# A change to a kernel

A Trainium2 kernel in Tile for eight cores. Each change is traced through the code before it is run; then its result is given, and at the end why.

## The inputs

From the reference program:

~~~python
D_MODEL = 1024
BATCH = 1
SEQ = 1024
DEPTH = 2
HEAD_DIM = 64
BLOCK = 128
WINDOW = 128
GRID_W = 64
A_HEADS = 6
A_KV_HEADS = 2
B_HEADS = 6
B_KV_HEADS = 2
C_HEADS = 6
C_V_DIM = 2 * HEAD_DIM
X_HEADS = 4
MEM_LEN = 256
REL_HEADS = 6
REL_BUCKETS = 32
REL_MAX_DIST = 128
ROPE_THETA = 10000.0
EPS = 1e-6
NEG_INF = -1e30
N_EVEN = (DEPTH + 1) // 2
N_ODD = DEPTH // 2
EVEN_MIX = (A_HEADS + B_HEADS + X_HEADS) * HEAD_DIM
ODD_MIX = C_HEADS * C_V_DIM + X_HEADS * HEAD_DIM
EVEN_SPLITS = (A_HEADS * HEAD_DIM, A_KV_HEADS * HEAD_DIM, A_KV_HEADS * HEAD_DIM,
               B_HEADS * HEAD_DIM, B_KV_HEADS * HEAD_DIM, B_KV_HEADS * HEAD_DIM,
               X_HEADS * HEAD_DIM, EVEN_MIX)
ODD_SPLITS = (C_HEADS * HEAD_DIM, C_HEADS * HEAD_DIM, C_HEADS * HEAD_DIM, C_HEADS * HEAD_DIM,
              C_HEADS * C_V_DIM, X_HEADS * HEAD_DIM, ODD_MIX)
EVEN_IN = sum(EVEN_SPLITS)
ODD_IN = sum(ODD_SPLITS)
kernel_name = "hybrid_window_axial_diff_encoder"
def setup_float32(seed: int = 0) -> dict:
    key = jax.random.key(0)
    ks = jax.random.split(key, 21)
    f32 = jnp.float32
    nrm = lambda k, shape, s: jax.random.normal(k, shape, f32) * s
    gain = lambda k, shape: 1.0 + 0.02 * jax.random.normal(k, shape, f32)
    dinv = D_MODEL ** -0.5
    return {
        "x": nrm(ks[0], (BATCH, SEQ, D_MODEL), 1.0),
        "mem": nrm(ks[1], (BATCH, MEM_LEN, D_MODEL), 1.0),
        "rel_bias": nrm(ks[2], (REL_BUCKETS, REL_HEADS), 0.5),
        "mem_norm": gain(ks[3], (D_MODEL,)),
        "final_norm": gain(ks[4], (D_MODEL,)),
        "even_norm": gain(ks[5], (N_EVEN, D_MODEL)),
        "even_w_in": nrm(ks[6], (N_EVEN, D_MODEL, EVEN_IN), dinv),
        "even_sink": nrm(ks[7], (N_EVEN, A_HEADS), 1.0),
        "even_q_norm": gain(ks[8], (N_EVEN, HEAD_DIM)),
        "even_k_norm": gain(ks[9], (N_EVEN, HEAD_DIM)),
        "even_w_mem_kv": nrm(ks[10], (N_EVEN, D_MODEL, 2 * X_HEADS * HEAD_DIM), dinv),
        "even_w_out": nrm(ks[11], (N_EVEN, EVEN_MIX, D_MODEL), EVEN_MIX ** -0.5),
        "odd_norm": gain(ks[12], (N_ODD, D_MODEL)),
        "odd_w_in": nrm(ks[13], (N_ODD, D_MODEL, ODD_IN), dinv),
        "odd_lambda_q1": nrm(ks[14], (N_ODD, HEAD_DIM), 0.1),
        "odd_lambda_k1": nrm(ks[15], (N_ODD, HEAD_DIM), 0.1),
        "odd_lambda_q2": nrm(ks[16], (N_ODD, HEAD_DIM), 0.1),
        "odd_lambda_k2": nrm(ks[17], (N_ODD, HEAD_DIM), 0.1),
        "odd_subln": gain(ks[18], (N_ODD, C_V_DIM)),
        "odd_w_mem_kv": nrm(ks[19], (N_ODD, D_MODEL, 2 * X_HEADS * HEAD_DIM), dinv),
        "odd_w_out": nrm(ks[20], (N_ODD, ODD_MIX, D_MODEL), ODD_MIX ** -0.5),
    }
def setup_float32(seed=0):
    import zlib
    import numpy as np
    out = dict(_drawn_inputs(seed))
    spreads = {}
    factors = {'mem_norm': 8.0,
     'final_norm': 23.778,
     'even_norm': 8.0,
     'even_sink': 8.0,
     'even_q_norm': 8.0,
     'even_k_norm': 8.0,
     'odd_norm': 4.071,
     'odd_lambda_q1': 200.0,
     'odd_subln': 200.0}
    for name, (base, spread) in spreads.items():
        noise = np.random.default_rng([zlib.crc32(name.encode()), seed]).standard_normal(out[name].shape)
        drawn = base * np.exp(spread * noise) if base else spread * noise
        out[name] = __import__('jax').numpy.asarray(drawn.astype(out[name].dtype))
    for name, factor in factors.items():
        out[name] = (out[name] * factor).astype(out[name].dtype)
    return out
def setup_inputs():
    return {k: jnp.asarray(v).astype(jnp.bfloat16) for k, v in setup_float32(0).items()}
~~~

## The kernel

This version passes the check below. Parts that the changes do not touch are left out, as marked.

~~~python
import math
from contextlib import ExitStack
import ml_dtypes
import numpy as np
import concourse.bass as bass
from concourse import mybir
from concourse.libnrt import PhysicalAddress, get_dma_mask_from_physical, logical_to_physical_core_id
F32 = mybir.dt.float32
BF16 = mybir.dt.bfloat16
F16 = mybir.dt.float16
ALU = mybir.AluOpType
ACTF = mybir.ActivationFunctionType
AX = mybir.AxisListType
PSUM = bass.MemoryType.PSUM
DRAM = bass.MemoryType.DRAM
NEG = -1e30
EPS = 1e-6
GROUPS = [list(range(8))]
LAM_INIT = 0.8 - 0.6 * math.exp(-0.3)
LINE = 2560
WL = 1664
def input_shard_spec():
    c8 = ("core_a", "core_b", "hbm")
    return {
        "x": (None, c8, None),
        "even_w_mem_kv": (None, None, c8),
        "odd_w_mem_kv": (None, None, c8),
    }
def _bucket(rel):
    n = np.abs(rel)
    nf = np.maximum(n, 1).astype(np.float32)
    large = 8 + (
        np.log(nf / np.float32(8)) / np.float32(math.log(16.0)) * np.float32(8)
    ).astype(np.int32)
    large = np.minimum(large, 15)
    return np.where(rel > 0, 16, 0) + np.where(n < 8, n, large)
def _onehot():
    m = np.zeros((33, LINE), np.float32)
    for x in range(2048):
        m[int(_bucket(np.array(1023 - x))), x] = 1.0
    for x in range(2048, 2560):
        rel = 255 - (x - 2048)
        row = int(_bucket(np.array(rel))) if abs(rel) <= 128 else 32
        m[row, x] = 1.0
    return m.astype(ml_dtypes.bfloat16)
def _rope():
    inv = 1.0 / (10000.0 ** (np.arange(0, 32, 2, dtype=np.float32) / 32))
    t = np.arange(1024)
    ang = np.concatenate(
        [(t // 64).astype(np.float32)[:, None] * inv, (t % 64).astype(np.float32)[:, None] * inv], -1
    )
    c, s = np.cos(ang).reshape(1024, 2, 1, 16), np.sin(ang).reshape(1024, 2, 1, 16)
    c = np.repeat(c, 2, axis=2).reshape(1024, 64)
    s = np.repeat(s, 2, axis=2).reshape(1024, 64)
    return np.concatenate([c, s], -1).astype(np.float32)
def chip_of(arm):
    rank = arm.logical % 8
    return rank, [
        PhysicalAddress.from_phys(logical_to_physical_core_id(arm.logical - rank + q, 0)) for q in range(8)
    ]
def kernel(tc, ins, outs):
    nc = tc.nc
    ET = mybir.EngineType
    with tc.manual_schedule(engines={ET.PE, ET.Activation, ET.DVE, ET.Pool, ET.SP}):
        _body(tc, nc, ins, outs[0])
def _body(tc, nc, ins, out):
    V, S, T, G = nc.vector, nc.scalar, nc.tensor, nc.gpsimd
    P = 128
    oh_d = nc.inline_tensor(_onehot(), "onehot_c")
# ... lines 70 to 75 left out
    vt_d = nc.inline_tensor(vt, "valid_c")
    with ExitStack() as es:
        cp = es.enter_context(tc.tile_pool(name="cp", bufs=1))
        wp = es.enter_context(tc.tile_pool(name="wp", bufs=2))
        ps_s = es.enter_context(tc.tile_pool(name="ps_s", bufs=2, space=PSUM))
        ps_t = es.enter_context(tc.tile_pool(name="ps_t", bufs=2, space=PSUM))
        ps_o = es.enter_context(tc.tile_pool(name="ps_o", bufs=2, space=PSUM))
        dp = es.enter_context(tc.tile_pool(name="dp", bufs=1, space=DRAM))
        def ctile(shape, dt, name, tag=None):
            return cp.tile(shape, dt, name=name, tag=tag or name)
        def s_tile(shape=(128, 1024)):
            return ps_s.tile(list(shape), F32, name="s", tag="s")
        def t_tile(shape, dt):
            return ps_t.tile(list(shape), dt, name="t", tag="t")
        def o_tile(n=512):
            return ps_o.tile([128, n], F32, name="o", tag="o")
        ld = nc.sync.dma_start
        win = ctile([128, 2, 384], F16, "win", "m5")
        ev = ctile([128, 8, 384], F16, "ev", "eva")
# ... lines 95 to 101 left out
        oh = ctile([33, WL], BF16, "oh", "m1")
        tab = ctile([33, 6], BF16, "tab")
        vtt = ctile([128, 2], F32, "vtt")
        sink = ctile([128, 6], BF16, "sink")
        w0kv = ctile([128, 8, 512], BF16, "w0kv", "t8")
        w0q = ctile([128, 8, 1024], BF16, "w0q", "wq")
        w0g = ctile([128, 8, 1024], BF16, "w0g", "wg")
        mb = ctile([128, 2, 1024], BF16, "mb", "m3")
        wm = ctile([128, 8, 128], BF16, "wm")
        w0d = ins["even_w_in"][0, :, :].rearrange("(k p) c -> p k c", p=128)
        w1d = ins["odd_w_in"][0, :, :].rearrange("(k p) c -> p k c", p=128)
        def ldw(dst, o, src, a, b, step):
            for k in range(0, 8, step):
                ld(out=dst[:, k:k + step, o:o + b - a], in_=src[:, k:k + step, a:b])
        def send(cc, sem, dst, src):
            inc = cc.remote_dma_broadcast_einops(dst, src, remote_sem=sem, repeat="R p f -> S p R f")
            cc.wait_inc(sem, inc, acquire=[dst])
        ld(out=xb[:], in_=ins["x"][0, :, :])
        V.memset(tab[:], NEG)
        warm = ctile([128, 512], F16, "warm", "q32")
        V.memset(warm[:], 0.0)
        S.dma_start(out=idb[:], in_=idb_d[:, :])
        S.dma_start(out=gn[0:8, :], in_=ins["even_norm"][0, :].rearrange("(k p) -> k p", p=128))
        S.dma_start(out=tab[0:32, :], in_=ins["rel_bias"][:, :])
        mhalf = ctile([128, 16], F32, "mhalf")
        G.memset(mhalf[:], -0.5)
        G.dma_start(out=gn[8:16, :], in_=ins["mem_norm"][:].rearrange("(k p) -> k p", p=128))
        G.dma_start(out=idh[:], in_=id_d[:, :])
        G.dma_start(out=gqk[:, 0, :], in_=ins["even_q_norm"][0:1, :].to_broadcast([128, 64]))
        G.dma_start(out=gqk[:, 1, :], in_=ins["even_k_norm"][0:1, :].to_broadcast([128, 64]))
        G.memset(win[:], 0.0)
        ones = ctile([128, 128], F16, "ones")
        G.memset(ones[:], 1.0)
        es0 = es.enter_context(ExitStack())
        cc0 = es0.enter_context(
            tc.collective(replica_groups=GROUPS, shared_outs=[win[:], ev[:], evm[:]], sems=3)
        )
        ld(out=oh[:, 1152:WL], in_=oh_d[:, 2048:LINE])
        ldw(w0kv, 0, w0d, 384, 640, 4)
        pid_s = nc.sync.partition_id()
        ld(out=rope[:].rearrange("p a b -> p (a b)"), in_=rope_d[bass.ds(pid_s * 128, 128), :])
        ldw(w0kv, 256, w0d, 1024, 1280, 4)
        ldw(w0q, 0, w0d, 0, 384, 4)
        ldw(w0q, 768, w0d, 1280, 1536, 4)
        wps = o_tile()
        def warm_pe(n, new=False):
            w = o_tile() if new else wps
            for _ in range(n):
                T.matmul(w[:], ones[:] if new else warm[:, 0:128], wo0[:, 0, 0:512] if new else warm[:], start=True, stop=True)
        def pow_mhalf(dst, src, w):
            G.tensor_tensor(dst, src, mhalf[:, 0:w], op=ALU.pow)
        def rsqrt_mean(dst, ss, n, w):
            V.tensor_scalar(dst, ss, 1.0 / n, EPS, op0=ALU.mult, op1=ALU.add)
            pow_mhalf(dst, dst, w)
        def sumsq(src, dst):
            junk = wp.tile([128, 1024], F16, name="junk", tag="e", bufs=4)
            S.activation(junk[:], src, ACTF.Square, accum_out=dst)
        def copy_out(eng, dst, src):
            if eng is S:
                S.activation(dst, src, ACTF.Copy)
            else:
                eng.tensor_copy(dst, src)
        warm_pe(4)
        ssx = ctile([128, 4], F32, "ssx")
        rx = ctile([128, 4], F32, "rx")
        rx8 = ctile([128, 2], F32, "rx8")
# ... lines 168 to 178 left out
        V.tensor_copy(xT[:], tp[:])
        V.tensor_scalar(rx[:, 0:1], ssx[:, 0:1], 1.0 / 1024, EPS, op0=ALU.mult, op1=ALU.add)
        pow_mhalf(rx[:, 0:1], rx[:, 0:1], 1)
        for k in range(8):
            if k % 3 == 2:
                G.tensor_scalar(hi0[:, k, :], xT[:, k, :], gT[:, k:k + 1], None, op0=ALU.mult)
            else:
                S.activation(hi0[:, k, :], xT[:, k, :], ACTF.Copy, scale=gT[:, k:k + 1])
        line_sb = ctile([6, WL], BF16, "line_sb", "m2")
        line_d = dp.tile([6, 1152], BF16, name="line_d")
        lineA_d = dp.tile([6, 512], BF16, name="lineA_d")
        def bias_line(a, b, n):
            lp = o_tile()
            T.matmul(lp[0:6, 0:b - a], tab[:], oh[:, a:b], start=True, stop=True)
            copy_out(V if n else S, line_sb[:, a:b], lp[0:6, 0:b - a])
            warm_pe(n)
        bias_line(1152, WL, 3)
        ld(out=lineA_d[:], in_=line_sb[:, 1152:WL])
        biasA = ctile([128, 6, 384], BF16, "biasA", "m6")
        lA_ap = lineA_d[:]
        ld(out=biasA[:], in_=bass.AP(lA_ap.tensor, lA_ap.offset, [[1, 128], [512, 6], [1, 384]]))
        ld(out=vtt[:], in_=vt_d[bass.ds(pid_s, 1), :].to_broadcast([128, 2]))
        ld(out=sink[:], in_=ins["even_sink"][0:1, :].to_broadcast([128, 6]))
        for k in range(8):
            V.scalar_tensor_tensor(
                lo0[:, k, :], xT[:, k, :], gT[:, k:k + 1], hi0[:, k, :], op0=ALU.mult, op1=ALU.subtract
            )
        V.tensor_scalar(rx8[:, 0:1], rx[:, 0:1], 0.125, None, op0=ALU.mult)
        V.tensor_scalar(rx8[:, 1:2], rx[:, 0:1], 0.5, None, op0=ALU.mult)
        rt = ctile([128, 2, 2, 64], F32, "rt")
        for qk in (1, 0):
            for cs in range(2):
                V.scalar_tensor_tensor(
                    rt[:, qk, cs, :], rope[:, cs, :], 0.125 if qk == 0 else 1.0, gqk[:, qk, :],
                    op0=ALU.mult, op1=ALU.mult,
                )
        payA = ctile([128, 384], F16, "payA")
        payB = ctile([128, 384], F16, "payB")
        paym = ctile([128, 384], F16, "paym")
        def proj_hi(ps, w, a, b, klo):
            for k in range(8):
                T.matmul(ps[:, 0:b - a], hi0[:, k, :], w[:, k, a:b], start=(k == 0), stop=(k == 7 and klo == 0))
        def proj_lo(ps, w, a, klo):
            for k in range(8):
                T.matmul(ps[:, 0:klo], lo0[:, k, :], w[:, k, a:a + klo], start=False, stop=(k == 7))
        def rope_combine(dst, t1, t2):
            d = dst.rearrange("p h (s t q) -> p (h s) t q", s=2, t=2)
            a = t1.rearrange("p h (s t q) -> p (h s) t q", s=2, t=2)
            b = t2.rearrange("p h (s t q) -> p (h s) t q", s=2, t=2)
            V.tensor_tensor(d[:, :, 0, :], a[:, :, 0, :], b[:, :, 1, :], op=ALU.subtract)
            V.tensor_tensor(d[:, :, 1, :], b[:, :, 0, :], a[:, :, 1, :], op=ALU.add)
        ka = s_tile((128, 512))
        kb = s_tile((128, 512))
        k32 = ctile([128, 2, 64], F32, "k32")
        bk32 = ctile([128, 2, 64], F32, "bk32")
        rk32 = ctile([128, 2, 64], F32, "rk32")
        ssk = ctile([128, 2], F32, "ssk")
        rsk = ctile([128, 2], F32, "rsk")
        kt = ctile([128, 2, 2, 64], F32, "kt")
        kst = ctile([128, 4, 2, 64], F16, "kst")
        def k_T(a, dst):
            tk = t_tile([128, 2, 128], F16)
            for i in range(2):
                T.transpose(tk[:, i, :], kst[:, a + i, :, :].rearrange("p a b -> p (a b)"), idh[:])
            V.tensor_copy(dst, tk[:].rearrange("p a b -> p (a b)"))
        proj_hi(ka, w0kv, 0, 256, 128)
        proj_lo(ka, w0kv, 0, 128)
        S.activation(k32[:], ka[:, 0:128], ACTF.Copy, scale=rx[:, 0:1])
        S.activation(payA[:, 256:384], ka[:, 128:256], ACTF.Copy, scale=rx[:, 0:1])
        V.tensor_copy(kst[:, 0:2, 0, :], k32[:])
        V.tensor_tensor(kst[:, 0:2, 1, :], k32[:], kst[:, 0:2, 0, :], op=ALU.subtract)
        proj_hi(kb, w0kv, 256, 512, 128)
        k_T(0, payA[:, 0:256])
        proj_lo(kb, w0kv, 256, 128)
        for arm in tc.SwitchCoreId([mybir.EngineType.Pool], n=128):
            rank, chip = chip_of(arm)
            arrive = 0
            for d in (-1, 1):
                if 0 <= rank + d < 8:
                    to = chip[rank + d]
                    cc0.remote_dma(
                        win[:, (1 - d) // 2, :], payA[:], remote_sem=cc0.sems[0],
                        pid=to.pnc, routing_id=to.rid,
                        dma_engine_mask=get_dma_mask_from_physical(chip[rank].phys, to.phys),
                    )
                    arrive += get_dma_mask_from_physical(to.phys, chip[rank].phys).bit_count()
            cc0.wait_inc(cc0.sems[0], arrive, acquire=[win[:]])
        V.tensor_copy(w0q[0:1, 0, 384:392], payA[0:1, 0:8])
        ldw(w0q, 384, w0d, 640, 1024, 4)
        S.activation(bk32[:], kb[:, 0:128], ACTF.Copy, scale=rx[:, 0:1])
        ksq = wp.tile([128, 1024], F32, name="ksq", tag="big", bufs=2)
        for h in range(2):
            S.activation(ksq[:, h * 64:h * 64 + 64], bk32[:, h, :], ACTF.Square, accum_out=ssk[:, h:h + 1])
        S.activation(payB[:, 256:384], kb[:, 128:256], ACTF.Copy, scale=rx[:, 0:1])
        for cs in range(2):
            V.tensor_tensor(
                kt[:, cs, :, :], bk32[:], rt[:, 1, cs:cs + 1, :].to_broadcast([128, 2, 64]), op=ALU.mult
            )
        rope_combine(rk32[:], kt[:, 0, :, :], kt[:, 1, :, :])
        rsqrt_mean(rsk[:], ssk[:], 64, 2)
        for h in range(2):
            V.tensor_scalar(kst[:, 2 + h, 0, :], rk32[:, h, :], rsk[:, h:h + 1], None, op0=ALU.mult)
            V.scalar_tensor_tensor(
                kst[:, 2 + h, 1, :], rk32[:, h, :], rsk[:, h:h + 1], kst[:, 2 + h, 0, :],
                op0=ALU.mult, op1=ALU.subtract,
            )
        qa = s_tile((128, 512))
        proj_hi(qa, w0q, 0, 384, 384)
        proj_lo(qa, w0q, 0, 384)
        q32 = ctile([128, 6, 64], F32, "q32", "q32")
        bq32 = ctile([128, 6, 64], F32, "bq32")
        S.activation(q32[:], qa[:, 0:384], ACTF.Copy, scale=rx8[:, 0:1])
        k_T(2, payB[:, 0:256])
        send(cc0, cc0.sems[1], ev[:], payB[:])
        V.tensor_copy(mb[0:1, 0, 0:8], payB[0:1, 0:8])
        for t in range(2):
            ld(out=mb[:, t, :], in_=ins["mem"][0, t * 128:(t + 1) * 128, :])
        ld(out=oh[:, 0:1152], in_=oh_d[:, bass.ds(pid_s * 128, 1152)])
        ldw(w0g, 0, w0d, 1536, 2560, 1)
        ld(out=wm[:, :, 0:64], in_=ins["even_w_mem_kv"][0, :, :].rearrange("(k p) c -> p k c", p=128))
        ld(out=wm[:, :, 64:128], in_=ins["odd_w_mem_kv"][0, :, :].rearrange("(k p) c -> p k c", p=128))
        wo0 = ctile([128, 8, 1024], BF16, "wo0", "wo")
        wo0d = ins["even_w_out"][0, :, :].rearrange("(k p) c -> p k c", p=128)
        ldw(wo0, 0, wo0d, 0, 1024, 1)
        w1kv = [ctile([128, 8, 384], BF16, f"w1kv{i}", f"evo{i}") for i in range(4)]
        for i in range(4):
            ldw(w1kv[i], 0, w1d, 768 + 384 * i, 1152 + 384 * i, 4)
        g1 = ctile([128, 1024], BF16, "g1", "gx")
        ld(out=g1[:], in_=ins["odd_norm"][0:1, :].to_broadcast([128, 1024]))
        lv = ctile([128, 4, 64], BF16, "lv")
        for i, n in enumerate(("odd_lambda_q1", "odd_lambda_k1", "odd_lambda_q2", "odd_lambda_k2")):
            ld(out=lv[:, i, :], in_=ins[n][0:1, :].to_broadcast([128, 64]))
        sub = ctile([128, 128], BF16, "sub")
        ld(out=sub[:], in_=ins["odd_subln"][0:1, :].to_broadcast([128, 128]))
        w1q = ctile([128, 8, 1024], BF16, "w1q", "wq")
        ldw(w1q, 0, w1d, 0, 768, 2)
        ldw(w1q, 768, w1d, 2304, 2560, 4)
        w1g = ctile([128, 8, 1024], BF16, "w1g", "wg")
        ldw(w1g, 0, w1d, 2560, 3584, 1)
        qT = ctile([128, 16, 2, 128], F16, "qT", "t8")
        def q_split(src, nh):
            qs = wp.tile([128, 6, 2, 2, 64], F16, name="qs", tag="qs", bufs=2)
            V.tensor_copy(qs[:, 0:nh, 0, 0, :], src)
            V.tensor_tensor(qs[:, 0:nh, 1, 0, :], src, qs[:, 0:nh, 0, 0, :], op=ALU.subtract)
            G.tensor_copy(qs[:, 0:nh, 0, 1, :], qs[:, 0:nh, 0, 0, :])
            G.tensor_copy(qs[:, 0:nh, 1, 1, :], qs[:, 0:nh, 1, 0, :])
            return qs
        def q_T(qs, a, n, h0, eng):
            tq = t_tile([128, n, 2, 128], F16)
            for j in range(n):
                for hl in range(2):
                    T.transpose(tq[:, j, hl, :], qs[:, a + j, hl, :, :].rearrange("p a b -> p (a b)"), idh[:])
            copy_out(eng, qT[:, h0:h0 + n, :, :], tq[:])
        qsA = q_split(q32[:], 6)
        V.tensor_scalar(biasA[:, :, 256:384], biasA[:, :, 256:384], vtt[:, 0:1], None, op0=ALU.add)
        V.tensor_scalar(biasA[:, :, 0:128], biasA[:, :, 0:128], vtt[:, 1:2], None, op0=ALU.add)
        qb = s_tile((128, 512))
        proj_hi(qb, w0q, 384, 768, 384)
        q_T(qsA, 0, 3, 0, S)
        q_T(qsA, 3, 3, 3, S)
        proj_lo(qb, w0q, 384, 384)
        S.activation(bq32[:], qb[:, 0:384], ACTF.Copy, scale=rx[:, 0:1])
        ssq = ctile([128, 6], F32, "ssq")
        rsq = ctile([128, 6], F32, "rsq")
        sqj = ctile([128, 6, 64], F32, "sqj")
        V.tensor_tensor(sqj[:], bq32[:], bq32[:], op=ALU.mult)
        V.tensor_reduce(ssq[:], sqj[:], axis=AX.X, op=ALU.add)
        rsqrt_mean(rsq[:], ssq[:], 64, 6)
        t1 = ctile([128, 6, 64], F32, "t1", "sqj")
        t2 = ctile([128, 6, 64], F32, "t2", "t2")
        bqr = ctile([128, 6, 64], F32, "bqr", "q32")
        mT = ctile([128, 8, 256], BF16, "mT", "m4")
        tms = [None, None]
        def mem_T(kk):
            tms[kk] = t_tile([128, 4, 256], BF16)
            for k in range(4):
                for t in range(2):
                    c = (kk * 4 + k) * 128
                    T.transpose(tms[kk][:, k, t * 128:(t + 1) * 128], mb[:, t, c:c + 128], idb[:])
        def mem_copy(kk):
            S.activation(mT[:, kk * 4:kk * 4 + 4, :], tms[kk][:], ACTF.Copy)
        nsink = ctile([128, 6], F32, "nsink")
        V.tensor_scalar(nsink[:], sink[:], -1.0, None, op0=ALU.mult)
        y0 = ctile([128, 1024], F16, "y0", "n3")
        def exp_rows(dst, src, nm, l, scale=1.0):
            S.activation(dst, src, ACTF.Exp, bias=nm, scale=scale, accum_out=l)
        def e_tile():
            return wp.tile([128, 1024], F16, name="e", tag="e", bufs=4)
        def et_tile():
            return wp.tile([128, 8, 128], F16, name="et", tag="et", bufs=3)
        def probs_T(e, nt, eng):
            tt = t_tile([128, 8, 128], F16)
            for t in range(nt):
                T.transpose(tt[:, t, :], e[:, t * 128:(t + 1) * 128], idh[:])
            et = et_tile()
            copy_out(eng, et[:, 0:nt, :], tt[:, 0:nt, :])
            return et
        def run_units(units, lag_t, lag_pv, after=()):
# ... lines 377 to 390 left out
        def nothing(st=None):
            return st
        def scale_gate(yt, o, r, sg, yc, nh):
            n = nh * 64
            tmp = wp.tile([128, 6, 64], F32, name="ftmp", tag="ftmp", bufs=1)
            V.tensor_tensor(
                tmp[:, 0:nh, :], o[:, 0:n].rearrange("p (h c) -> p h c", h=nh),
                r.unsqueeze(2).to_broadcast([128, nh, 64]), op=ALU.mult,
            )
            G.tensor_tensor(
                yt[:, yc:yc + n], tmp[:, 0:nh, :].rearrange("p h c -> p (h c)"), sg[:, yc:yc + n], op=ALU.mult
            )
        def gate_unit(hT, wf, rhalf, sg):
            def s():
# ... lines 405 to 411 left out
                th = wp.tile([128, 1024], F32, name="th", tag="big", bufs=2)
                S.activation(th[:], gps[:], ACTF.Tanh, scale=rhalf)
                zr = wp.tile([128, 1024], F32, name="zr", tag="big", bufs=2)
                S.activation(zr[:], gps[:], ACTF.Copy, scale=rhalf)
                return th, zr
            def stt(x):
                V.scalar_tensor_tensor(sg[:], x[0][:], 1.0, x[1][:], op0=ALU.add, op1=ALU.mult)
            return s, stt
        def cross_unit(qTf, mkTf, mvf, sg, yt, k=None):
            lx = wp.tile([128, 4], F32, name="xl", tag="xl")
            def s():
                xs = s_tile((128, 4, 256))
                for h in range(4):
                    terms = qTf(h)
                    for i, lh in enumerate(terms):
                        T.matmul(xs[:, h, :], lh, mkTf(h), start=(i == 0), stop=(i == len(terms) - 1))
                mx = wp.tile([128, 4], F32, name="xmx", tag="xmx")
                V.tensor_reduce(mx[:], xs[:], axis=AX.X, op=ALU.max, negate=True)
                return xs, mx
            def ex(x):
                xs, mx = x
                e = e_tile()
                for h in range(4):
                    exp_rows(e[:, h * 256:(h + 1) * 256], xs[:, h, :], mx[:, h:h + 1], lx[:, h:h + 1])
                return e
            def t(e):
                return probs_T(e, 8, S)
            def pv(et):
                o = o_tile()
                for h in range(4):
                    for t in range(2):
                        T.matmul(
                            o[:, h * 64:h * 64 + 64], et[:, h * 2 + t, :], mvf(h, t), start=(t == 0), stop=(t == 1)
                        )
                V.reciprocal(lx[:], lx[:])
                if k is not None:
                    V.tensor_scalar(lx[:], lx[:], k, None, op0=ALU.mult)
                scale_gate(yt, o, lx[:], sg, 768, 4)
# ... lines 450 to 455 left out
        def a_unit(hp):
            a = hp * 2
            def s():
                sp = s_tile((128, 2, 512))
                for j in range(2):
                    h = a + j
                    kv = h // 3
                    sj = sp[:, j, 0:384].rearrange("p (b c) -> p b c", b=3)
                    c = kv * 128
                    for hl in range(2):
                        T.matmul(
                            sj[:, 1, :], qT[:, h, hl, :], payA[:, c:c + 128], start=(hl == 0), stop=(hl == 1)
                        )
                    for hl in range(2):
                        T.matmul(
                            sj[:, 0::2, :], qT[:, h, hl, :], win[:, :, c:c + 128], start=(hl == 0), stop=(hl == 1)
                        )
                sa = wp.tile([128, 2, 384], F32, name="sa", tag="big", bufs=2)
                for j in range(2):
                    h = a + j
                    V.tensor_tensor_reduce(
                        sa[:, j, :], sp[:, j, 0:384], biasA[:, h, ::-1], -1.0, 3e38, ALU.add, ALU.min, nmA[:, h:h + 1]
                    )
                V.tensor_tensor(nmA[:, a:a + 2], nmA[:, a:a + 2], nsink[:, a:a + 2], op=ALU.min)
                return sa
            def ex(sa):
                e = e_tile()
                for j in range(2):
                    h = a + j
                    exp_rows(e[:, j * 384:(j + 1) * 384], sa[:, j, :], nmA[:, h:h + 1], lA[:, h:h + 1], scale=-1.0)
                return e
            def t(e):
                return probs_T(e, 6, V)
            def pv(et):
                if hp == 0:
                    oA[0] = o_tile()
                o = oA[0]
                for j in range(2):
                    h = a + j
                    kv = h // 3
                    c = 256 + kv * 64
                    for t, v in enumerate((win[:, 0, :], payA[:], win[:, 1, :])):
                        T.matmul(
                            o[:, h * 64:h * 64 + 64], et[:, j * 3 + t, :], v[:, c:c + 64],
                            start=(t == 0), stop=(t == 2),
                        )
            return s, ex, t, pv
# ... lines 503 to 507 left out
            def s():
                sp = s_tile()
                for j in range(2):
                    for hl in range(2):
                        T.matmul(
                            sp[:, j * 512:(j + 1) * 512], qT[:, 6 + h, hl, :],
                            ev[:, 4 * j:4 + 4 * j, kv * 128:128 + kv * 128],
                            start=(hl == 0), stop=(hl == 1),
                        )
                V.tensor_reduce(nmB[:, h:h + 1], sp[:], axis=AX.X, op=ALU.max, negate=True)
                return sp
            def ex(sp):
                e = e_tile()
                exp_rows(e[:], sp[:], nmB[:, h:h + 1], lB[:, h:h + 1])
                return e
            def t(e):
                return probs_T(e, 8, S if h in (1, 3) else V)
# ... lines 525 to 551 left out
        def mem_keys():
            G.tensor_copy(
                mk1n[:].rearrange("p t h c -> p h t c"),
                evm[:, 0:4, 256:384].rearrange("p h (t c) -> p h t c", t=2),
            )
            G.tensor_copy(mv1[:], evm[:, 4:8, 256:384])
            G.memset(qT1[:], 0.0)
            tmk = t_tile([128, 4, 256], F16)
            for h in range(4):
                for t in range(2):
                    T.transpose(tmk[:, h, t * 128:(t + 1) * 128], evm[:, h, t * 128:t * 128 + 128], idh[:])
            V.tensor_copy(mkT0[:], tmk[:])
        def mem_keys1():
            tmk1 = t_tile([128, 2, 256], F16)
            for pr in range(2):
                for t in range(2):
                    T.transpose(
                        tmk1[:, pr, t * 128:(t + 1) * 128],
                        mk1n[:, t, 2 * pr:2 * pr + 2, :].rearrange("p a b -> p (a b)"), idh[:],
                    )
            S.activation(mkT1[:], tmk1[:], ACTF.Copy)
# ... lines 573 to 575 left out
        def chunk_T(i, a, b, eng):
            dt, ident = (F16, idh) if i == 0 else (BF16, idb)
            ty = t_tile([128, b - a, 128], dt)
            for k in range(a, b):
                T.transpose(ty[:, k - a, :], ys[i][:, k * 128:(k + 1) * 128], ident[:])
            copy_out(eng, yTs[i][:, a:b, :], ty[:])
        pps = [None, None]
        def out_mm(i, wo, ks, js=(0, 1), start=False, stop=False):
            for j in js:
                if start:
                    pps[j] = s_tile((128, 512))
                for k in ks:
                    T.matmul(
                        pps[j][:], yTs[i][:, k, :], wo[:, k, j * 512:(j + 1) * 512],
                        start=(start and k == ks[0]), stop=(stop and k == ks[-1]),
                    )
# ... lines 592 to 595 left out
            sg0, y0,
        )
        au = [a_unit(h) for h in range(3)]
        ea0 = au[0][0]()
        V.tensor_tensor(t1[:], bq32[:], rt[:, 0, 0:1, :].to_broadcast([128, 6, 64]), op=ALU.mult)
        V.tensor_tensor(t2[:], bq32[:], rt[:, 0, 1:2, :].to_broadcast([128, 6, 64]), op=ALU.mult)
        rope_combine(bqr[:], t1[:], t2[:])
        xp = s_tile((128, 512))
        proj_hi(xp, w0q, 768, 1024, 256)
        proj_lo(xp, w0q, 768, 256)
        xq32 = ctile([128, 4, 64], F32, "xq32")
        S.activation(xq32[:], xp[:, 0:256], ACTF.Copy, scale=rx8[:, 0:1])
        mem_T(0)
        mem_copy(0)
        ea0 = au[0][1](ea0)
        V.tensor_tensor(bqr[:], bqr[:], rsq[:].unsqueeze(2).to_broadcast([128, 6, 64]), op=ALU.mult)
        qsB = q_split(bqr[:], 6)
        mem_T(1)
        mem_copy(1)
        ea1 = au[1][0]()
        ea1 = au[1][1](ea1)
        for t in range(2):
            sumsq(mb[:, t, :], ssx[:, 1 + t:2 + t])
        ta0 = au[0][2](ea0)
        q_T(qsB, 0, 3, 6, V)
        q_T(qsB, 3, 3, 9, V)
        ea2 = au[2][0]()
        ea2 = au[2][1](ea2)
        V.tensor_tensor(seA[:], nmA[:], nsink[:], op=ALU.subtract)
        S.activation(seA[:], seA[:], ACTF.Exp)
        rsqrt_mean(rx[:, 1:3], ssx[:, 1:3], 1024, 2)
        bias_line(0, 512, 0)
        bias_line(512, 1024, 0)
        ta1 = au[1][2](ea1)
        qsX = q_split(xq32[:], 4)
        hm = ctile([128, 2, 8, 256], F16, "hm", "t12")
        for k in range(8):
            S.activation(hm[:, 0, k, :], mT[:, k, :], ACTF.Copy, scale=gT[:, 8 + k:9 + k])
            V.scalar_tensor_tensor(
                hm[:, 1, k, :], mT[:, k, :], gT[:, 8 + k:9 + k], hm[:, 0, k, :], op0=ALU.mult, op1=ALU.subtract
# ... lines 636 to 641 left out
        ld(out=line_d[:], in_=line_sb[:, 0:1152])
# ... lines 643 to 685 left out
        def lam_a():
            for i in range(2):
                V.tensor_tensor(lprod[:, i, :], lv[:, 2 * i, :], lv[:, 2 * i + 1, :], op=ALU.mult)
            V.tensor_reduce(lsum[:], lprod[:], axis=AX.X, op=ALU.add)
            S.activation(lexp[:], lsum[:], ACTF.Exp)
# ... lines 691 to 703 left out
        def sm(i):
            st[i] = un[i][0]()
        def ex(i):
            st[i] = un[i][1](st[i])
        def tr(i):
            st[i] = un[i][2](st[i])
        def pv(i):
            un[i][3](st[i])
# ... lines 712 to 739 left out
        out_mm(0, wo0, [0, 1, 2, 3, 4], start=True)
# ... lines 741 to 744 left out
        out_mm(0, wo0, [5], stop=True)
# ... lines 746 to 760 left out
        def half(t, j):
            return t[:, j * 512:(j + 1) * 512]
        def add_sq(xout, xin, i, j):
            V.tensor_tensor(half(xout, j), pps[j][:], half(xin, j), op=ALU.add)
            junk = wp.tile([128, 1024], F16, name="junk", tag="e", bufs=4)
            S.activation(junk[:, 0:512], half(xout, j), ACTF.Square, accum_out=ss1[:, 2 * i + j:2 * i + j + 1])
        def x_rsqrt(i):
            V.tensor_tensor(ss1[:, 2 * i:2 * i + 1], ss1[:, 2 * i:2 * i + 1], ss1[:, 2 * i + 1:2 * i + 2], op=ALU.add)
            rsqrt_mean(r1[:, 2 * i:2 * i + 1], ss1[:, 2 * i:2 * i + 1], 1024, 1)
        add_sq(x1, xb, 0, 0)
        G.tensor_tensor(half(h1, 0), half(x1, 0), half(g1, 0), op=ALU.mult)
        add_sq(x1, xb, 0, 1)
        V.tensor_tensor(half(h1, 1), half(x1, 1), half(g1, 1), op=ALU.mult)
# ... lines 774 to 782 left out
        def proj1_T(ps, w, o, blocks):
            for i in blocks:
                for k in range(8):
                    T.matmul(
                        ps[:, i * 128:(i + 1) * 128], w[:, k, o + i * 128:o + (i + 1) * 128], hT1[:, k, :],
                        start=(k == 0), stop=(k == 7),
                    )
# ... lines 790 to 815 left out
        evo = [ctile([128, 8, 256], BF16, f"evo{i}", f"evo{i}") for i in range(4)]
# ... lines 817 to 819 left out
        ld(out=gf[:], in_=ins["final_norm"][:].unsqueeze(0).to_broadcast([128, 1024]))
# ... lines 821 to 840 left out
        def gate_half(j):
            gps = o_tile()
            for k in range(8):
                T.matmul(gps[:], hT1[:, k, :], w1g[:, k, j * 512:(j + 1) * 512], start=(k == 0), stop=(k == 7))
            S.activation(half(th1, j), gps[:], ACTF.Tanh, scale=r1[:, 1:2])
            return gps
        def gate_stt(j, gps):
            V.scalar_tensor_tensor(half(sg1, j), half(th1, j), 1.0, gps[:], op0=ALU.add, op1=ALU.mult)
            a, n = (0, 4) if j == 0 else (512, 2)
            s3 = sg1[:, a:a + n * 128].rearrange("p (h e) -> p h e", h=n)
            G.tensor_tensor(s3, s3, gsub[:].unsqueeze(1).to_broadcast([128, n, 128]), op=ALU.mult)
# ... lines 852 to 864 left out
        def c_unit(h):
            def s(i):
# ... lines 867 to 874 left out
                sb = wp.tile([128, 1024], F32, name="sb", tag="big", bufs=2)
# ... lines 876 to 879 left out
            def ex(x):
                e, sb, j12 = x
                exp_rows(e[:], sb[:], nmC[:, j12:j12 + 1], lC[:, j12:j12 + 1], scale=-1.0)
            def diag(es_):
                l1, l2 = lC[:, h:h + 1], lC[:, 6 + h:7 + h]
                E = V if h == 5 else G
                V.reciprocal(cC[:, h:h + 1], l2)
                E.tensor_tensor(cC[:, h:h + 1], cC[:, h:h + 1], l1, op=ALU.mult)
                d2 = wp.tile([128, 128], F16, name="d2", tag="d2")
                E.tensor_scalar(d2[:], idh[:], cC[:, h:h + 1], lam[:, 2:3], op0=ALU.mult, op1=ALU.mult)
                G.tensor_tensor(elC[:, h:h + 1], l1, l1, op=ALU.mult)
                G.tensor_scalar(elC[:, h:h + 1], elC[:, h:h + 1], lam[:, 3:4], None, op0=ALU.mult)
                return d2
            def t_half(es_, d2, et, half):
                tt = t_tile([128, 4, 128], F32)
                for t in range(4):
                    c = (half * 4 + t) * 128
                    T.matmul(tt[:, t, :], es_[0][0][:, c:c + 128], diag1[:], start=True, stop=False)
                    T.matmul(tt[:, t, :], es_[1][0][:, c:c + 128], d2[:], start=False, stop=True)
                copy_out(S if half == 0 else V, et[:, half * 4:half * 4 + 4, :], tt[:])
            def pv(et):
                oC[h] = o_tile(128)
                o = oC[h][:]
                for t in range(8):
                    T.matmul(
                        o, et[:, t, :], ev1v[:, t, h * 128:(h + 1) * 128], start=(t == 0), stop=(t == 7)
                    )
                sqj1 = wp.tile([128, 128], F32, name="sqj1", tag="sqj1")
                S.activation(sqj1[:], o, ACTF.Square, accum_out=ssC[:, h:h + 1])
            def fin():
                rv = rvC[:, h:h + 1]
                G.tensor_scalar(rv, ssC[:, h:h + 1], 1.0 / 128, elC[:, h:h + 1], op0=ALU.mult, op1=ALU.add)
                pow_mhalf(rv, rv, 1)
                G.tensor_tensor(rv, rv, r1[:, 1:2], op=ALU.mult)
            def fin_y():
                c = h * 128
                V.scalar_tensor_tensor(
                    y1[:, c:c + 128], oC[h][:], rvC[:, h:h + 1], sg1[:, c:c + 128],
                    op0=ALU.mult, op1=ALU.mult,
                )
# ... lines 920 to 978 left out
        V.tensor_tensor(half(xg, 1), half(x2, 1), half(gf, 1), op=ALU.mult)
        S.activation(fo[0][:], half(xg, 0), ACTF.Copy, scale=r1[:, 2:3])
        V.tensor_scalar(fo[1][:], half(xg, 1), r1[:, 2:3], None, op0=ALU.mult)
        for arm in tc.SwitchCoreId([mybir.EngineType.Pool, mybir.EngineType.SP], n=128):
# ... lines 983 to 995 left out
            if rank == 0:
                cc2.wait_entry_barrier(synchronizes=[e[:] for e in evo])
                for i in range(4):
                    cc2.wait_inc(cc2.sems[i], sum(m.bit_count() for m in masks[1:]), acquire=[evo[i][:]])
                    ld(
                        out=out[0, 128:1024, i * 256:(i + 1) * 256].rearrange("(r p) f -> p r f", p=128),
# ... lines 1002 to 1005 left out
~~~

## The check

Each version is built for the chip and then run in the instruction-level simulator with its race detector on. The run must end, and the outputs must be finite and agree with the reference within bounds. A version can fail by a data race, a semaphore race, a deadlock, NaN or inf, wrong values, a read of memory that it has not written, or a refusal by the build. The simulator fills memory that was never written with NaN and refuses most reads of bytes that still belong to an earlier tile. Tile gives a tile its slot at its first write; tiles of one tag take their slots in the order in which the code first writes them, while other ready work may be reordered; a deadlock over slots is found when the kernel is built. The race detector takes semaphore waits and drains, with what follows from them, as order. Queue order serves between TensorE's matmuls and transposes, except in the row-tile case below; on another engine it does not order a compute instruction's write after an earlier compute instruction's read, whatever the distance. It also counts as data races, when nothing orders them, two engines on one PSUM bank and 32-partition quadrant, reads included; two matmuls from different row tiles of one tiling mode into one bank and quadrant; and two Pool instructions in which different Q7 cores both read or both write the same 16 partitions, the cores being counted from each operand's start partition. A wait on an engine's compute instruction covers its earlier compute instructions. Most reads of SBUF or PSUM bytes last written under another tensor's name are refused, padding included.

## Change 1, to the kernel above

~~~diff
--- before.py
+++ after.py
@@ -140,9 +140,7 @@
         ldw(w0kv, 0, w0d, 384, 640, 4)
         pid_s = nc.sync.partition_id()
         ld(out=rope[:].rearrange("p a b -> p (a b)"), in_=rope_d[bass.ds(pid_s * 128, 128), :])
-        ldw(w0kv, 256, w0d, 1024, 1280, 4)
         ldw(w0q, 0, w0d, 0, 384, 4)
-        ldw(w0q, 768, w0d, 1280, 1536, 4)
         wps = o_tile()
         def warm_pe(n, new=False):
             w = o_tile() if new else wps
@@ -184,6 +182,7 @@
                 G.tensor_scalar(hi0[:, k, :], xT[:, k, :], gT[:, k:k + 1], None, op0=ALU.mult)
             else:
                 S.activation(hi0[:, k, :], xT[:, k, :], ACTF.Copy, scale=gT[:, k:k + 1])
+        biasA = ctile([128, 6, 384], BF16, "biasA", "m6")
         line_sb = ctile([6, WL], BF16, "line_sb", "m2")
         line_d = dp.tile([6, 1152], BF16, name="line_d")
         lineA_d = dp.tile([6, 512], BF16, name="lineA_d")
@@ -194,11 +193,8 @@
             warm_pe(n)
         bias_line(1152, WL, 3)
         ld(out=lineA_d[:], in_=line_sb[:, 1152:WL])
-        biasA = ctile([128, 6, 384], BF16, "biasA", "m6")
-        lA_ap = lineA_d[:]
-        ld(out=biasA[:], in_=bass.AP(lA_ap.tensor, lA_ap.offset, [[1, 128], [512, 6], [1, 384]]))
-        ld(out=vtt[:], in_=vt_d[bass.ds(pid_s, 1), :].to_broadcast([128, 2]))
-        ld(out=sink[:], in_=ins["even_sink"][0:1, :].to_broadcast([128, 6]))
+        ldw(w0kv, 256, w0d, 1024, 1280, 4)
+        ldw(w0q, 384, w0d, 640, 1024, 4)
         for k in range(8):
             V.scalar_tensor_tensor(
                 lo0[:, k, :], xT[:, k, :], gT[:, k:k + 1], hi0[:, k, :], op0=ALU.mult, op1=ALU.subtract
@@ -227,8 +223,6 @@
             b = t2.rearrange("p h (s t q) -> p (h s) t q", s=2, t=2)
             V.tensor_tensor(d[:, :, 0, :], a[:, :, 0, :], b[:, :, 1, :], op=ALU.subtract)
             V.tensor_tensor(d[:, :, 1, :], b[:, :, 0, :], a[:, :, 1, :], op=ALU.add)
-        ka = s_tile((128, 512))
-        kb = s_tile((128, 512))
         k32 = ctile([128, 2, 64], F32, "k32")
         bk32 = ctile([128, 2, 64], F32, "bk32")
         rk32 = ctile([128, 2, 64], F32, "rk32")
@@ -241,80 +235,6 @@
             for i in range(2):
                 T.transpose(tk[:, i, :], kst[:, a + i, :, :].rearrange("p a b -> p (a b)"), idh[:])
             V.tensor_copy(dst, tk[:].rearrange("p a b -> p (a b)"))
-        proj_hi(ka, w0kv, 0, 256, 128)
-        proj_lo(ka, w0kv, 0, 128)
-        S.activation(k32[:], ka[:, 0:128], ACTF.Copy, scale=rx[:, 0:1])
-        S.activation(payA[:, 256:384], ka[:, 128:256], ACTF.Copy, scale=rx[:, 0:1])
-        V.tensor_copy(kst[:, 0:2, 0, :], k32[:])
-        V.tensor_tensor(kst[:, 0:2, 1, :], k32[:], kst[:, 0:2, 0, :], op=ALU.subtract)
-        proj_hi(kb, w0kv, 256, 512, 128)
-        k_T(0, payA[:, 0:256])
-        proj_lo(kb, w0kv, 256, 128)
-        for arm in tc.SwitchCoreId([mybir.EngineType.Pool], n=128):
-            rank, chip = chip_of(arm)
-            arrive = 0
-            for d in (-1, 1):
-                if 0 <= rank + d < 8:
-                    to = chip[rank + d]
-                    cc0.remote_dma(
-                        win[:, (1 - d) // 2, :], payA[:], remote_sem=cc0.sems[0],
-                        pid=to.pnc, routing_id=to.rid,
-                        dma_engine_mask=get_dma_mask_from_physical(chip[rank].phys, to.phys),
-                    )
-                    arrive += get_dma_mask_from_physical(to.phys, chip[rank].phys).bit_count()
-            cc0.wait_inc(cc0.sems[0], arrive, acquire=[win[:]])
-        V.tensor_copy(w0q[0:1, 0, 384:392], payA[0:1, 0:8])
-        ldw(w0q, 384, w0d, 640, 1024, 4)
-        S.activation(bk32[:], kb[:, 0:128], ACTF.Copy, scale=rx[:, 0:1])
-        ksq = wp.tile([128, 1024], F32, name="ksq", tag="big", bufs=2)
-        for h in range(2):
-            S.activation(ksq[:, h * 64:h * 64 + 64], bk32[:, h, :], ACTF.Square, accum_out=ssk[:, h:h + 1])
-        S.activation(payB[:, 256:384], kb[:, 128:256], ACTF.Copy, scale=rx[:, 0:1])
-        for cs in range(2):
-            V.tensor_tensor(
-                kt[:, cs, :, :], bk32[:], rt[:, 1, cs:cs + 1, :].to_broadcast([128, 2, 64]), op=ALU.mult
-            )
-        rope_combine(rk32[:], kt[:, 0, :, :], kt[:, 1, :, :])
-        rsqrt_mean(rsk[:], ssk[:], 64, 2)
-        for h in range(2):
-            V.tensor_scalar(kst[:, 2 + h, 0, :], rk32[:, h, :], rsk[:, h:h + 1], None, op0=ALU.mult)
-            V.scalar_tensor_tensor(
-                kst[:, 2 + h, 1, :], rk32[:, h, :], rsk[:, h:h + 1], kst[:, 2 + h, 0, :],
-                op0=ALU.mult, op1=ALU.subtract,
-            )
-        qa = s_tile((128, 512))
-        proj_hi(qa, w0q, 0, 384, 384)
-        proj_lo(qa, w0q, 0, 384)
-        q32 = ctile([128, 6, 64], F32, "q32", "q32")
-        bq32 = ctile([128, 6, 64], F32, "bq32")
-        S.activation(q32[:], qa[:, 0:384], ACTF.Copy, scale=rx8[:, 0:1])
-        k_T(2, payB[:, 0:256])
-        send(cc0, cc0.sems[1], ev[:], payB[:])
-        V.tensor_copy(mb[0:1, 0, 0:8], payB[0:1, 0:8])
-        for t in range(2):
-            ld(out=mb[:, t, :], in_=ins["mem"][0, t * 128:(t + 1) * 128, :])
-        ld(out=oh[:, 0:1152], in_=oh_d[:, bass.ds(pid_s * 128, 1152)])
-        ldw(w0g, 0, w0d, 1536, 2560, 1)
-        ld(out=wm[:, :, 0:64], in_=ins["even_w_mem_kv"][0, :, :].rearrange("(k p) c -> p k c", p=128))
-        ld(out=wm[:, :, 64:128], in_=ins["odd_w_mem_kv"][0, :, :].rearrange("(k p) c -> p k c", p=128))
-        wo0 = ctile([128, 8, 1024], BF16, "wo0", "wo")
-        wo0d = ins["even_w_out"][0, :, :].rearrange("(k p) c -> p k c", p=128)
-        ldw(wo0, 0, wo0d, 0, 1024, 1)
-        w1kv = [ctile([128, 8, 384], BF16, f"w1kv{i}", f"evo{i}") for i in range(4)]
-        for i in range(4):
-            ldw(w1kv[i], 0, w1d, 768 + 384 * i, 1152 + 384 * i, 4)
-        g1 = ctile([128, 1024], BF16, "g1", "gx")
-        ld(out=g1[:], in_=ins["odd_norm"][0:1, :].to_broadcast([128, 1024]))
-        lv = ctile([128, 4, 64], BF16, "lv")
-        for i, n in enumerate(("odd_lambda_q1", "odd_lambda_k1", "odd_lambda_q2", "odd_lambda_k2")):
-            ld(out=lv[:, i, :], in_=ins[n][0:1, :].to_broadcast([128, 64]))
-        sub = ctile([128, 128], BF16, "sub")
-        ld(out=sub[:], in_=ins["odd_subln"][0:1, :].to_broadcast([128, 128]))
-        w1q = ctile([128, 8, 1024], BF16, "w1q", "wq")
-        ldw(w1q, 0, w1d, 0, 768, 2)
-        ldw(w1q, 768, w1d, 2304, 2560, 4)
-        w1g = ctile([128, 8, 1024], BF16, "w1g", "wg")
-        ldw(w1g, 0, w1d, 2560, 3584, 1)
         qT = ctile([128, 16, 2, 128], F16, "qT", "t8")
         def q_split(src, nh):
             qs = wp.tile([128, 6, 2, 2, 64], F16, name="qs", tag="qs", bufs=2)
@@ -329,24 +249,6 @@
                 for hl in range(2):
                     T.transpose(tq[:, j, hl, :], qs[:, a + j, hl, :, :].rearrange("p a b -> p (a b)"), idh[:])
             copy_out(eng, qT[:, h0:h0 + n, :, :], tq[:])
-        qsA = q_split(q32[:], 6)
-        V.tensor_scalar(biasA[:, :, 256:384], biasA[:, :, 256:384], vtt[:, 0:1], None, op0=ALU.add)
-        V.tensor_scalar(biasA[:, :, 0:128], biasA[:, :, 0:128], vtt[:, 1:2], None, op0=ALU.add)
-        qb = s_tile((128, 512))
-        proj_hi(qb, w0q, 384, 768, 384)
-        q_T(qsA, 0, 3, 0, S)
-        q_T(qsA, 3, 3, 3, S)
-        proj_lo(qb, w0q, 384, 384)
-        S.activation(bq32[:], qb[:, 0:384], ACTF.Copy, scale=rx[:, 0:1])
-        ssq = ctile([128, 6], F32, "ssq")
-        rsq = ctile([128, 6], F32, "rsq")
-        sqj = ctile([128, 6, 64], F32, "sqj")
-        V.tensor_tensor(sqj[:], bq32[:], bq32[:], op=ALU.mult)
-        V.tensor_reduce(ssq[:], sqj[:], axis=AX.X, op=ALU.add)
-        rsqrt_mean(rsq[:], ssq[:], 64, 6)
-        t1 = ctile([128, 6, 64], F32, "t1", "sqj")
-        t2 = ctile([128, 6, 64], F32, "t2", "t2")
-        bqr = ctile([128, 6, 64], F32, "bqr", "q32")
         mT = ctile([128, 8, 256], BF16, "mT", "m4")
         tms = [None, None]
         def mem_T(kk):
@@ -358,7 +260,6 @@
         def mem_copy(kk):
             S.activation(mT[:, kk * 4:kk * 4 + 4, :], tms[kk][:], ACTF.Copy)
         nsink = ctile([128, 6], F32, "nsink")
-        V.tensor_scalar(nsink[:], sink[:], -1.0, None, op0=ALU.mult)
         y0 = ctile([128, 1024], F16, "y0", "n3")
         def exp_rows(dst, src, nm, l, scale=1.0):
             S.activation(dst, src, ACTF.Exp, bias=nm, scale=scale, accum_out=l)
@@ -596,7 +497,112 @@
             sg0, y0,
         )
         au = [a_unit(h) for h in range(3)]
+        ka = s_tile((128, 512))
+        qa = s_tile((128, 512))
+        proj_hi(ka, w0kv, 0, 256, 128)
+        proj_lo(ka, w0kv, 0, 128)
+        S.activation(k32[:], ka[:, 0:128], ACTF.Copy, scale=rx[:, 0:1])
+        S.activation(payA[:, 256:384], ka[:, 128:256], ACTF.Copy, scale=rx[:, 0:1])
+        V.tensor_copy(kst[:, 0:2, 0, :], k32[:])
+        V.tensor_tensor(kst[:, 0:2, 1, :], k32[:], kst[:, 0:2, 0, :], op=ALU.subtract)
+        proj_hi(qa, w0q, 0, 384, 384)
+        k_T(0, payA[:, 0:256])
+        proj_lo(qa, w0q, 0, 384)
+        for arm in tc.SwitchCoreId([mybir.EngineType.Pool], n=128):
+            rank, chip = chip_of(arm)
+            arrive = 0
+            for d in (-1, 1):
+                if 0 <= rank + d < 8:
+                    to = chip[rank + d]
+                    cc0.remote_dma(
+                        win[:, (1 - d) // 2, :], payA[:], remote_sem=cc0.sems[0],
+                        pid=to.pnc, routing_id=to.rid,
+                        dma_engine_mask=get_dma_mask_from_physical(chip[rank].phys, to.phys),
+                    )
+                    arrive += get_dma_mask_from_physical(to.phys, chip[rank].phys).bit_count()
+            cc0.wait_inc(cc0.sems[0], arrive, acquire=[win[:]])
+        V.tensor_copy(biasA[0:1, 0, 0:8], payA[0:1, 0:8])
+        lA_ap = lineA_d[:]
+        ld(out=biasA[:], in_=bass.AP(lA_ap.tensor, lA_ap.offset, [[1, 128], [512, 6], [1, 384]]))
+        ld(out=vtt[:], in_=vt_d[bass.ds(pid_s, 1), :].to_broadcast([128, 2]))
+        ld(out=sink[:], in_=ins["even_sink"][0:1, :].to_broadcast([128, 6]))
+        ldw(w0q, 768, w0d, 1280, 1536, 4)
+        for t in range(2):
+            ld(out=mb[:, t, :], in_=ins["mem"][0, t * 128:(t + 1) * 128, :])
+        ld(out=oh[:, 0:1152], in_=oh_d[:, bass.ds(pid_s * 128, 1152)])
+        for k in range(2):
+            ld(out=w0g[:, k, :], in_=w0d[:, k, 1536:2560])
+        q32 = ctile([128, 6, 64], F32, "q32", "q32")
+        bq32 = ctile([128, 6, 64], F32, "bq32")
+        S.activation(q32[:], qa[:, 0:384], ACTF.Copy, scale=rx8[:, 0:1])
+        qsA = q_split(q32[:], 6)
+        V.tensor_scalar(biasA[:, :, 256:384], biasA[:, :, 256:384], vtt[:, 0:1], None, op0=ALU.add)
+        V.tensor_scalar(biasA[:, :, 0:128], biasA[:, :, 0:128], vtt[:, 1:2], None, op0=ALU.add)
+        V.tensor_scalar(nsink[:], sink[:], -1.0, None, op0=ALU.mult)
+        kb = s_tile((128, 512))
+        proj_hi(kb, w0kv, 256, 512, 128)
+        q_T(qsA, 0, 3, 0, S)
+        q_T(qsA, 3, 3, 3, S)
+        proj_lo(kb, w0kv, 256, 128)
+        S.activation(bk32[:], kb[:, 0:128], ACTF.Copy, scale=rx[:, 0:1])
+        ksq = wp.tile([128, 1024], F32, name="ksq", tag="big", bufs=2)
+        for h in range(2):
+            S.activation(ksq[:, h * 64:h * 64 + 64], bk32[:, h, :], ACTF.Square, accum_out=ssk[:, h:h + 1])
+        S.activation(payB[:, 256:384], kb[:, 128:256], ACTF.Copy, scale=rx[:, 0:1])
+        for cs in range(2):
+            V.tensor_tensor(
+                kt[:, cs, :, :], bk32[:], rt[:, 1, cs:cs + 1, :].to_broadcast([128, 2, 64]), op=ALU.mult
+            )
+        rope_combine(rk32[:], kt[:, 0, :, :], kt[:, 1, :, :])
+        rsqrt_mean(rsk[:], ssk[:], 64, 2)
         ea0 = au[0][0]()
+        for h in range(2):
+            V.tensor_scalar(kst[:, 2 + h, 0, :], rk32[:, h, :], rsk[:, h:h + 1], None, op0=ALU.mult)
+            V.scalar_tensor_tensor(
+                kst[:, 2 + h, 1, :], rk32[:, h, :], rsk[:, h:h + 1], kst[:, 2 + h, 0, :],
+                op0=ALU.mult, op1=ALU.subtract,
+            )
+        ea0 = au[0][1](ea0)
+        qb = s_tile((128, 512))
+        proj_hi(qb, w0q, 384, 768, 384)
+        k_T(2, payB[:, 0:256])
+        send(cc0, cc0.sems[1], ev[:], payB[:])
+        proj_lo(qb, w0q, 384, 384)
+        S.activation(bq32[:], qb[:, 0:384], ACTF.Copy, scale=rx[:, 0:1])
+        V.tensor_copy(w0g[0:1, 2, 0:8], payB[0:1, 0:8])
+        for k in range(2, 8):
+            ld(out=w0g[:, k, :], in_=w0d[:, k, 1536:2560])
+        ld(out=wm[:, :, 0:64], in_=ins["even_w_mem_kv"][0, :, :].rearrange("(k p) c -> p k c", p=128))
+        ld(out=wm[:, :, 64:128], in_=ins["odd_w_mem_kv"][0, :, :].rearrange("(k p) c -> p k c", p=128))
+        wo0 = ctile([128, 8, 1024], BF16, "wo0", "wo")
+        wo0d = ins["even_w_out"][0, :, :].rearrange("(k p) c -> p k c", p=128)
+        ldw(wo0, 0, wo0d, 0, 1024, 1)
+        w1kv = [ctile([128, 8, 384], BF16, f"w1kv{i}", f"evo{i}") for i in range(4)]
+        for i in range(4):
+            ldw(w1kv[i], 0, w1d, 768 + 384 * i, 1152 + 384 * i, 4)
+        g1 = ctile([128, 1024], BF16, "g1", "gx")
+        ld(out=g1[:], in_=ins["odd_norm"][0:1, :].to_broadcast([128, 1024]))
+        lv = ctile([128, 4, 64], BF16, "lv")
+        for i, n in enumerate(("odd_lambda_q1", "odd_lambda_k1", "odd_lambda_q2", "odd_lambda_k2")):
+            ld(out=lv[:, i, :], in_=ins[n][0:1, :].to_broadcast([128, 64]))
+        sub = ctile([128, 128], BF16, "sub")
+        ld(out=sub[:], in_=ins["odd_subln"][0:1, :].to_broadcast([128, 128]))
+        w1q = ctile([128, 8, 1024], BF16, "w1q", "wq")
+        ldw(w1q, 0, w1d, 0, 768, 2)
+        ldw(w1q, 768, w1d, 2304, 2560, 4)
+        w1g = ctile([128, 8, 1024], BF16, "w1g", "wg")
+        ldw(w1g, 0, w1d, 2560, 3584, 1)
+        ea1 = au[1][0]()
+        ssq = ctile([128, 6], F32, "ssq")
+        rsq = ctile([128, 6], F32, "rsq")
+        sqj = ctile([128, 6, 64], F32, "sqj")
+        V.tensor_tensor(sqj[:], bq32[:], bq32[:], op=ALU.mult)
+        V.tensor_reduce(ssq[:], sqj[:], axis=AX.X, op=ALU.add)
+        rsqrt_mean(rsq[:], ssq[:], 64, 6)
+        ea1 = au[1][1](ea1)
+        t1 = ctile([128, 6, 64], F32, "t1", "sqj")
+        t2 = ctile([128, 6, 64], F32, "t2", "t2")
+        bqr = ctile([128, 6, 64], F32, "bqr", "q32")
         V.tensor_tensor(t1[:], bq32[:], rt[:, 0, 0:1, :].to_broadcast([128, 6, 64]), op=ALU.mult)
         V.tensor_tensor(t2[:], bq32[:], rt[:, 0, 1:2, :].to_broadcast([128, 6, 64]), op=ALU.mult)
         rope_combine(bqr[:], t1[:], t2[:])
@@ -605,15 +611,12 @@
         proj_lo(xp, w0q, 768, 256)
         xq32 = ctile([128, 4, 64], F32, "xq32")
         S.activation(xq32[:], xp[:, 0:256], ACTF.Copy, scale=rx8[:, 0:1])
+        V.tensor_tensor(bqr[:], bqr[:], rsq[:].unsqueeze(2).to_broadcast([128, 6, 64]), op=ALU.mult)
+        qsB = q_split(bqr[:], 6)
         mem_T(0)
         mem_copy(0)
-        ea0 = au[0][1](ea0)
-        V.tensor_tensor(bqr[:], bqr[:], rsq[:].unsqueeze(2).to_broadcast([128, 6, 64]), op=ALU.mult)
-        qsB = q_split(bqr[:], 6)
         mem_T(1)
         mem_copy(1)
-        ea1 = au[1][0]()
-        ea1 = au[1][1](ea1)
         for t in range(2):
             sumsq(mb[:, t, :], ssx[:, 1 + t:2 + t])
         ta0 = au[0][2](ea0)
~~~

### Trace

1. The hunks in order.
 - SP: the `w0kv[256:512]` and `w0q[768:1024]` loads leave the opening.
 - `biasA = ctile(...)` (tag m6) moves above `line_sb`.
 - After the `lineA_d` store, the `biasA`, `vtt` and `sink` loads leave; `w0kv` 256 and `w0q` 384 loads enter.
 - The early k/q block, its Pool exchange, the weight loads, `qsA`, the `qb` block and the `nsink` op leave.
 - After `au`, all of it returns as: ka, qa, exchange, kb, unit 0 scores, qb, `send`, later loads, unit 1 scores, xp. New gate writes go to `biasA[0:1, 0, 0:8]` and `w0g[0:1, 2, 0:8]`.
 - `mem_T` and `mem_copy` now follow `qsB`.

2. Tag "s", two slots of two banks. The first-write order is ka(0), qa(1), kb(0), sp0(1), qb(0), sp1(1), xp(0), sp2(1). kb needs ka's two ScalarE reads, coded before it. sp0 needs `q32`'s read of qa. qb needs `bk32` and the `payB` copy. sp1 needs unit 0's VectorE reduces; xp needs `bq32`; sp2 needs unit 1's reduces. Every release is coded ahead of its successor.

3. Tag "t8" holds `w0kv`, then `qT`. Does `qT` wait on something behind it? `q_T(qsA, 0, 3, 0, S)` makes ScalarE's first write to `qT`, coded before `proj_lo(kb, w0kv, 256, 128)`, the last read of `w0kv`. ScalarE therefore waits for that `proj_lo`. TensorE must get there without ScalarE: kb hi is free to run, then six transposes into one "t" tile and six into the next. Two t slots exist; the first is clear of older work, the second takes `k_T(0)`'s slot after its VectorE copy. `proj_lo(kb)` then reads only `lo0` and `w0kv`, so it runs and frees the slot. `bk32` follows the copies on ScalarE, with nothing of TensorE's between. A wait on later-coded work of another engine is also what `w1q` (tag wq) does against xp's reads of `w0q`. No cycle here.

4. Next t tiles: `k_T(2)` takes the first q_T slot after its ScalarE copy, then `tms[0]`, `tms[1]`, `ta0`. `k_T(2)` needs `kst[2:4]`, written by VectorE after unit 0's reduces, which need sp0, which precedes qb on TensorE. It closes.

5. Pool: does the exchange wait block what feeds it? `payA` comes from ScalarE and from `k_T(0)`; neither uses Pool after the earlier `hi0` work. Each core sends before `wait_inc`. `q_split`'s two Pool copies and the `rsk` pow follow that wait; `payB` needs that pow. The second `send` then waits for eight cores whose sends depend only on neighbour exchanges already described. The `rsq` pow and `qsB` copies come after it and feed no `payB`.

6. Gate writes. `biasA` row 0 is written from `payA[0:1, 0:8]`, then the full load overwrites all 384 columns by six, a tracked WAW; `vtt` adds and unit reads follow. `w0g[0:1, 2, 0:8]` is written, then the k=2 load covers it. k = 0, 1 come from the first loop, 2 to 7 from the second: all eight. Both are legal VectorE SBUF copies.

7. Moved loads against first reads. `w0kv[256:512]` precedes kb; `w0q[384:768]` precedes qb; `w0q[768:1024]` precedes xp; `sink` precedes `nsink`, which precedes `au[0][0]`; `oh[:, 0:1152]` precedes `bias_line(0, 512, 0)`. `mb` is loaded in full with no gate before `mem_T`.

8. SP order: the `w1q` and `w1g` loads still follow everything TensorE needs up to xp, and `line_d` still follows them. `w1q` waits for xp, which needs no later SP load. The gate that frees `w0g` is partly left out, but its SP predecessors are the same set.

9. Other tags. "q32": warm, `q32`, `bqr`, with `qsA`'s reads before `bqr`. "sqj": the reduce precedes `t1`. "big": `ksq`, sa0, sa1, sa2; sa1 needs `ksq`'s ScalarE squares and sa2 needs exp 0, all earlier. "e": junk, e0, e1, junk, junk, e2; e2 takes e0's slot after `ta0`, which is coded first. No tile is added, so space does not grow.

10. Unit 0 reads `win` after `acquire=[win[:]]`, and `payA` after its copies. Left-out lines 525 to 551 and 592 to 595 lie between old and new places; whether any names a moved tile is not visible.

11. No fault was followed to a failure. The riskiest change is `qT` over `w0kv` in tag t8; `proj_lo(kb, w0kv, 256, 128)`, reachable with two t slots, closes it. A pass is forecast.

Verdict before the run: it passes the check (chance of passing: 82 in 100).

### Result

The version passed the check.

## Why change 1 passed

A near version read memory that it had not written, or went out of bounds:

~~~text
concourse.bass_interp.WorkerFailure: Worker process crashed during simulation: 1 (exit code 1), 2 (exit code 1), 3 (exit code 1), 4 (exit code 1), 5 (exit code 1), 6 (exit code 1), 7 (exit code 1), 8 (exit code 1)
Worker 1 raised RuntimeError: Attempt to read data for sbuf tensor sink_125 (id: 18) accessed memory that's uninitialized
(The other workers' errors are in this exception's `raised`, and on stderr.)
~~~

From that version to this one:

~~~diff
--- before.py
+++ after.py
@@ -261,5 +261,4 @@
             S.activation(mT[:, kk * 4:kk * 4 + 4, :], tms[kk][:], ACTF.Copy)
         nsink = ctile([128, 6], F32, "nsink")
-        V.tensor_scalar(nsink[:], sink[:], -1.0, None, op0=ALU.mult)
         y0 = ctile([128, 1024], F16, "y0", "n3")
         def exp_rows(dst, src, nm, l, scale=1.0):
@@ -540,4 +539,5 @@
         V.tensor_scalar(biasA[:, :, 256:384], biasA[:, :, 256:384], vtt[:, 0:1], None, op0=ALU.add)
         V.tensor_scalar(biasA[:, :, 0:128], biasA[:, :, 0:128], vtt[:, 1:2], None, op0=ALU.add)
+        V.tensor_scalar(nsink[:], sink[:], -1.0, None, op0=ALU.mult)
         kb = s_tile((128, 512))
         proj_hi(kb, w0kv, 256, 512, 128)
~~~

The place where it could most easily have broken is the read of `sink`. Its load, `ld(out=sink[:], ...)`, now stands after the neighbour exchange, next to the `vtt` load. Its only printed reader is `V.tensor_scalar(nsink[:], sink[:], -1.0, None, op0=ALU.mult)`. The line that keeps it right is that same read, moved down behind the `vtt` adds and before `kb = s_tile((128, 512))`.

The near version differs only there: it leaves the read just after `nsink = ctile(...)`, ahead of the load in code order. Its message, all eight workers failing and worker 1 on `sink_125` with "accessed memory that's uninitialized", fits that pair; the instruction is not named, but the two differing hunks move nothing else.

The rule comes from the code's order and Tile's dependency tracking: a read depends on writes already coded. A load coded later becomes a write after that read, so nothing makes the read wait for it. In the kernel before the change the `sink` load stood earlier than the `nsink` line, which protected it. With the read moved, load, `nsink` and `au[0][0]()` stand in that order. What the near version would do on a chip is not run.

The trace in hindsight. Step 7 decided it: "`sink` precedes `nsink`, which precedes `au[0][0]`". The closing step ranked `qT` over `w0kv` as riskiest; the near run points to `sink`.

Step 5 takes `cc0.wait_inc` itself for a wait that Pool executes: "`q_split`'s two Pool copies and the `rsk` pow follow that wait", and "The second `send` then waits for eight cores". `cc0.wait_inc` as called executes nothing and itself holds no engine; later accesses of `win` or `ev` on this core wait for the count. Step 5's conclusion of no block still holds.

Steps 3, 8 and 9 lean partly on left-out lines: earlier t tiles, the gate that frees `w0g`, and the first junk tile. Step 10 named its left-out lines openly. The pass settles, at the build and in the simulator, that no cycle or unwritten read arises from them.

To carry over. When a change moves a tile's load later, find every reader of the bytes which that load writes, small one-off operations included, and check that each is still coded after the load; Tile orders a read only behind writes coded before it.
